# A change to a kernel

A Trainium2 kernel in raw Bass. Each change is traced through the code before it is run; then its result is given, and at the end why.

## The inputs

From the reference program:

~~~python
D_MODEL = 1024
BATCH = 1
SEQ = 256
DEPTH = 2
MLA_HEADS = 8
MLA_NOPE = 64
MLA_ROPE = 32
MLA_QK = MLA_NOPE + MLA_ROPE
MLA_V = 64
Q_LORA = 384
KV_LORA = 256
ROPE_THETA = 10000.0
Q_BLOCK = 128
MLA_WIDTH = MLA_HEADS * MLA_V
HG_HEADS = 4
HG_DK = 128
HG_DV = 128
HG_CHUNK = 32
HG_KW = HG_HEADS * HG_DK
HG_WIDTH = HG_HEADS * HG_DV
D_FF = -(-8 * D_MODEL // (3 * 256)) * 256
NORM_EPS = 1e-6
IN_SPLITS = (Q_LORA, KV_LORA, MLA_ROPE, HG_KW, HG_KW, HG_WIDTH, HG_WIDTH, D_MODEL, D_MODEL)
D_IN = sum(IN_SPLITS)
HEAD_DIM = 64
N_ATTN_HEADS = 8
N_KV_HEADS = 2
GQA_GROUP = N_ATTN_HEADS // N_KV_HEADS
ATTN_WIDTH = N_ATTN_HEADS * HEAD_DIM
KV_WIDTH = N_KV_HEADS * HEAD_DIM
ROPE_DIM = HEAD_DIM // 4
ROPE_THETA_2 = 500000.0
DILATED_PATTERNS = ((128, 1), (512, 4), (2048, 16))
ATTN_BLOCK = 128
SSM_HEAD_DIM = 64
SSM_HEADS = 16
SSM_INNER = SSM_HEADS * SSM_HEAD_DIM
SSM_GROUPS = 2
D_STATE = 128
CONV_WIDTH = 4
CHUNK = 128
CONV_CH = SSM_INNER + 2 * SSM_GROUPS * D_STATE
def setup_inputs(seed=0):
    out = dict(first_inputs(seed))
    for name, value in second_inputs(seed + 1).items():
        if name != "x":
            out[name + "_2"] = value
    return out
def setup_inputs(seed=0):
    import zlib
    import numpy as np
    out = dict(_drawn_inputs(seed))
    spreads = {}
    factors = {'mla_norm_cq': 8.0,
     'mla_norm_ckv': 8.0,
     'mla_q_norm': 8.0,
     'mla_k_norm': 8.0,
     'hg_out_norm': 3.833,
     'conv_b_2': 5.426,
     'ssm_norm_2': 14.013,
     'norm_ffn_2': 3.865,
     'final_norm_2': 8.146}
    for name, (base, spread) in spreads.items():
        noise = np.random.default_rng([zlib.crc32(name.encode()), seed]).standard_normal(out[name].shape)
        drawn = base * np.exp(spread * noise) if base else spread * noise
        out[name] = __import__('jax').numpy.asarray(drawn.astype(out[name].dtype))
    for name, factor in factors.items():
        out[name] = (out[name] * factor).astype(out[name].dtype)
    return out
~~~

## The kernel

This version passes the check below. Parts that the changes do not touch are left out, as marked.

~~~python
import math
from contextlib import ExitStack
import numpy as np
import concourse.bass as bass
from concourse import mybir
F32 = mybir.dt.float32
F32R = mybir.dt.float32r
I32 = mybir.dt.int32
U8 = mybir.dt.uint8
ALU = mybir.AluOpType
ACT = mybir.ActivationFunctionType
AX = mybir.AxisListType
P = 128
T = 256
NT = T // P
D = 1024
KD = D // P
DEPTH = 2
FF = 2816
FW = 256
FSTEPS = FF // FW
RING = 6
SLOT = 1024
QL, KVL, RA = 384, 256, 32
HA, NOPE, DQK, DV = 8, 64, 96, 64
# ... lines 26 to 28 left out
HB, HKV, DB = 8, 2, 64
RB = 16
SH, SP, SI, SN = 16, 64, 1024, 128
# ... lines 32 to 34 left out
XD = XBC + SH
# ... lines 36 to 45 left out
        self.k, self.layer = 0, None
    def begin(self, layer):
        self.layer = layer
    def mark(self, name=None):
        self.k += 1
        if name is not None:
            self.table[self.layer, name] = self.k
        return self.sem, 1
# ... lines 54 to 59 left out
    def at(self, layer, name):
        return self.sem, (self.old[layer, name] if self.old else 1)
    def now(self, layer):
        return self.sem, self.k
class Chunk:
    def __init__(self, name, weight, rows, col, ncols, nk, ktiles, stat, tile0, wide=False):
        self.name, self.weight, self.rows, self.col, self.ncols = name, weight, rows, col, ncols
        self.ktiles, self.stat, self.tile0, self.wide = ktiles, stat, tile0, wide
        self.slots = [(k, min(nk, ktiles - k)) for k in range(0, ktiles, nk)]
def plan_a():
    ch = {}
    def add(*args, **kw):
        ch[args[0]] = Chunk(*args, **kw)
# ... lines 73 to 112 left out
def plan_b():
    ch = {}
    def add(*args, **kw):
        ch[args[0]] = Chunk(*args, **kw)
    for i in range(3):
        add(f"qkv{i}", "w_in_2", D, 256 * i, 256, 4, KD, "h", 0)
    for i in range(4):
        add(f"xd{i}", "w_in_2", D, 1792 + 388 * i, 388, 2, KD, "h", 0)
    for i in range(2):
# ... lines 122 to 135 stand in the diff
    return ch, plan
class Order:
    def __init__(self, chunks, plan):
        self.chunks, self.plan = chunks, plan
        self.slot_no, self.turn, self.before, self.pair, self.pair_turn = {}, {}, {}, {}, {}
# ... lines 141 to 156 left out
        self.slots = self.ffn0 + 6 * FSTEPS
# ... lines 158 to 171 left out
CH_A, PLAN_A = plan_a()
CH_B, PLAN_B = plan_b()
ORD = (Order(CH_A, PLAN_A), Order(CH_B, PLAN_B))
READ_A = {"hq": ("act", "hq.t1"), "hf": ("act", "hf.t1"), "hi": ("act", "hi.t1"), "hg": ("act", "hg.t1")}
READ_A.update({f"{n}{i}": ("act", f"{n}{i}.t1") for n in ("mla", "uq", "ukv") for i in range(2)})
READ_A.update({f"gate{i}": ("act", f"gate{i}.t1") for i in range(4)})
READ_A.update({f"{n}{i}": ("dve", f"{n}{i}.t1") for n in ("pa", "pb", "wo") for i in range(2)})
READ_B = {f"qkv{i}": ("act", f"qkv{i}.t1") for i in range(3)}
# ... lines 180 to 203 stand in the diff
BASE, SLOTS = {}, []
for _layer in LAYERS:
    BASE[_layer] = len(SLOTS)
    SLOTS += [(_layer, _s) for _s in range(ORD[_layer[0]].slots)]
# ... lines 208 to 213 left out
def build(nc, A, out, table):
    ctx = ExitStack()
    with ctx:
        def sb(name, shape, dt=F32):
            return ctx.enter_context(nc.sbuf_tensor(name, shape, dt))
        def sem(name):
            return ctx.enter_context(nc.semaphore(name))
# ... lines 221 to 227 left out
        w_lo = sb("w_lo", [P, RING, SLOT], F32R)
# ... lines 229 to 239 left out
        ssm = sb("ssm", [P, 352])
        rows = sb("rows", [P, P])
        conv = sb("conv", [P, 60])
        arena = sb("arena", [P, 26112])
        acc = [ctx.enter_context(nc.psum_tensor(f"acc{i}", [P, 512], F32)) for i in range(4)]
        misc = [ctx.enter_context(nc.psum_tensor(f"misc{i}", [P, 512], F32)) for i in range(4)]
        ident = const[:, C_ID:C_ID + P]
        tri = const[:, C_TRI:C_TRI + P]
        stat = {"h": (h_hi, h_lo), "st": (st_hi, st_lo)}
        def carve(at, *shape):
            v = arena[:, at:at + int(np.prod(shape))]
            names = "abcd"[:len(shape)]
            if len(shape) == 1:
                return v
            return v.rearrange(f"p ({' '.join(names)}) -> p {' '.join(names)}",
                               **{c: s for c, s in zip(names[1:], shape[1:])})
# ... lines 256 to 260 left out
        X = carve(4096, 2, 1024)
# ... lines 262 to 267 left out
        AT = carve(22528, HG, 3, P)
        sq = carve(14336, 2, 16, DQK)
        hdump = carve(14336, NT, HG, DK)
        zqkv = carve(4096, NT, 768)
        xd = carve(5632, NT, XD)
# ... lines 273 to 279 stand in the diff
        ys = carve(2048, NT, SI)
        qkT = (carve(14336, 16, T), carve(10784, HB + HKV, T))
        va = (carve(13312, NT, HA, DV), zqkv[:, :, 640:768].rearrange("p t (h d) -> p t h d", h=HKV))
        Sx = (carve(24064, 2, 512), carve(22852, 2, 512))
        PTx = (carve(25088, 2, 512), carve(23876, 2, 512))
        att = (carve(6144, NT, 512), carve(21828, NT, 512))
        oh = carve(7168, NT, 512)
        rope = (carve(24064, 4, 16, 16), carve(24900, 4, NT * 10, 8))
        prm = ssm[:, 0:48]
        dt_u, dt_m, dt_v, dt_a = (ssm[:, 48 + 32 * i:80 + 32 * i] for i in range(4))
        ea = ssm[:, 176:192]
        cs = ssm[:, 192:240]
        ncx = ssm[:, 240:256]
        cosb, sinb, angs = ssm[:, 256:272], ssm[:, 272:288], ssm[:, 288:304]
        turns_, wrap = ssm[:, 304:320], ssm[:, 320:336]
        posf = ssm[:, 336:338]
        posi = sb("posi", [P, NT], I32)
        PE, AC, DV_, PO = (Progress(nc, ctx, n, table) for n in
# ... lines 298 to 301 left out
        landed = [sem(f"weights_landed{r}") for r in range(RING)]
# ... lines 303 to 308 left out
        def par_at(layer):
            block, l = layer
            return par_in, l * PARS[block] + (DEPTH * PARS[0] if block else 0) + PARS[block]
# ... lines 312 to 319 left out
        def bc(ap, shape):
            return ap.to_broadcast(shape)
# ... lines 322 to 408 left out
        def _(pe):
            def product(dst, st, k, t, rhs_hi, rhs_lo, first, last):
                hi, lo = st
                cols = slice(t * P, (t + 1) * P)
# ... lines 413 to 419 left out
            def run_slot(layer, name, i):
# ... lines 421 to 423 left out
                k0, nk = c.slots[i]
# ... lines 425 to 438 left out
                for kk in range(nk):
                    k = k0 + kk
                    if name == "qkv0" and k == 2:
                        shared(layer, "nT2")
                        shared(layer, "nT3")
# ... lines 444 to 450 stand in the diff
                        for half in range(2 if c.wide else 1):
                            n = 512 if c.wide else c.ncols
# ... lines 453 to 459 stand in the diff
                o = ORD[block]
                u = o.turn[name]
                if u >= 4:
# ... lines 463 to 468 left out
            def transposes(layer, name, blocks, n=P):
# ... lines 470 to 472 left out
                tr.then_inc(*PE.mark(name))
            def scores(layer, g):
# ... lines 475 to 479 left out
                for i, hd in enumerate(heads):
                    mm = pe.matmul(b[:, i * keys:(i + 1) * keys], qk[0:d, hd, nq * P:(nq + 1) * P],
                                   qk[0:d, HB + hd // group, 0:keys], start=True, stop=True)
                mm.then_inc(*PE.mark(f"S{g}"))
            def weigh(layer, g):
# ... lines 485 to 489 left out
                heads, nk = (range(4 * g, 4 * g + 4), 1) if g < 2 else (range(2 * g - 4, 2 * g - 2), 2)
                for i, hd in enumerate(heads):
                    for k in range(nk):
                        at = (i * nk + k) * P
                        mm = pe.matmul(b[:, i * 64:(i + 1) * 64], pt[:, at:at + P],
# ... lines 495 to 531 left out
            def shared_a(layer, name, kind, i):
# ... lines 533 to 560 left out
                elif name == "GX":
                    pe.wait_ge(*DV_.at(layer, "X8"))
                    b = bank_of(layer, name)
                    for hd in range(HG):
                        mm = pe.matmul(b[:, hd * P:(hd + 1) * P], X[:, 0, hd * T:hd * T + P],
                                       X[:, 0, hd * T + P:hd * T + T], start=True, stop=True)
                    mm.then_inc(*PE.mark(name))
                elif kind == "oH":
# ... lines 569 to 572 left out
                    for hd in range(HG):
                        cols = slice(hd * P, (hd + 1) * P)
                        if i == 0:
                            mm = pe.matmul(b[:, cols], AT[:, hd, 0, :], vh[:, 0, cols], start=True, stop=True)
                        else:
                            pe.matmul(b[:, cols], AT[:, hd, 2, :], vh[:, 0, cols], start=True, stop=False)
                            mm = pe.matmul(b[:, cols], AT[:, hd, 1, :], vh[:, 1, cols], start=False, stop=True)
                    mm.then_inc(*PE.mark(name))
# ... lines 581 to 591 left out
            def shared_b(layer, name, kind, i):
                if kind == "cvT":
                    pe.wait_ge(*par_at(layer))
                    b = bank_of(layer, name)
                    pe.transpose(b[:, 0:P], rows[:, :], ident).then_inc(*PE.mark(name))
                elif kind == "qkT":
                    if i == 0:
                        pe.wait_ge(*DV_.at(layer, "qk"))
# ... lines 600 to 607 stand in the diff
                    pe.wait_ge(*AC.at(layer, f"conv_silu{i % 2}"))
                    t, half = i // 2, i % 2
                    transposes(layer, name, [cv[:, 4 * half + k, t * P:(t + 1) * P] for k in range(4)])
                elif kind == "cb":
# ... lines 612 to 614 left out
                    pe.matmul(b[:, T:T + P], cv[:, 8 + i, P:T], cv[:, 10 + i, P:T], start=True, stop=True)\
                        .then_inc(*PE.mark(name))
                elif name == "cs":
# ... lines 618 to 621 left out
                    pe.matmul(b[:, 32:48], bc(tri[:, P - 1:P], [P, P]), dt_a[:, 0:16], start=True, stop=True)\
                        .then_inc(*PE.mark(name))
                elif kind == "cr":
                    b = bank_of(layer, name)
                    for n, (hd, t) in enumerate((hd, t) for hd in (2 * i, 2 * i + 1) for t in range(NT)):
                        a = dt_a[:, 16 * t + hd:16 * t + hd + 1]
                        mm = pe.matmul(b[:, n * P:(n + 1) * P], bc(a, [P, P]), tri, start=True, stop=True)
# ... lines 629 to 643 stand in the diff
                    transposes(layer, name, [ys[:, t, k * P:(k + 1) * P] for k in (2 * i, 2 * i + 1)
                                             for t in range(NT)])
                else:
                    raise ValueError(name)
            def feed_forward(layer):
                o = ORD[layer[0]]
                base = BASE[layer] + o.ffn0
                def gate_up(g, i, behind, between=None):
                    pe.wait_ge(*DV_.at(layer, behind))
                    banks = acc[0:2] if i == 0 else misc[2:4]
                    for q in range(4):
# ... lines 655 to 662 left out
                        for kk in range(2):
                            for t in range(NT):
                                at = kk * 512
                                mm = product(banks[t][:, :], stat["h"], 2 * q + kk, t,
# ... lines 667 to 669 left out
                        mm.then_inc(*PE.slot("used", g + q))
                def turn(i):
# ... lines 672 to 677 left out
                def half_down(g, i, half, tiles=range(NT)):
                    for t in tiles:
                        at = half * 512
                        mm = product(acc[2 * half + t][:, :], stat["st"], (g - base) % 2 + (2 if i == 10 else 0), t,
# ... lines 682 to 736 left out
        def _(act):
            split = [0]
            def split_until(layer, n):
                n = min(BASE[layer] + n, TOTAL)
                for g in range(split[0], n):
                    act.wait_ge(*landed_at(g))
                    if g >= RING:
                        act.wait_ge(*PE.of("used", g - RING))
                    w = words(g)
                    act.activation(w_hi[:, g % RING, 0:w], w_raw[:, g % RING, 0:w], ACT.Copy)\
                        .then_inc(*AC.slot("hi", g))
                split[0] = max(split[0], n)
            def wait_bank(layer, name):
                split_until(layer, ORD[layer[0]].before["misc", name] + LOOK)
                act.wait_ge(*PE.at(layer, name))
                return misc[ORD[layer[0]].turn[name] % 4]
# ... lines 753 to 759 left out
            def operand(layer, name):
                where, tile, n, scale = OPERANDS[layer[0]][name]
                b = wait_bank(layer, name)
                dst = stat[where][0][:, tile:tile + n, :].rearrange("p k t -> p (k t)")
                act.activation(dst, b[:, 0:n * T], ACT.Copy, scale=scale).then_inc(*AC.mark(f"hi.{name}"))
# ... lines 765 to 784 left out
            def softmax(layer, g, scale):
                block = layer[0]
                split_until(layer, ORD[block].before["misc", f"S{g}"] + LOOK)
                act.wait_ge(*DV_.at(layer, f"S{g}"))
                n, keys = (4, P) if g < 2 else (2, T)
                for i in range(n):
                    v = Sx[block][:, g % 2, i * keys:(i + 1) * keys]
                    c = (g % 4) * 4 + i
                    e = act.activation(v, v, ACT.Exp, scale=scale, bias=small[:, 144 + c:145 + c],
                                       accum_out=small[:, 160 + c:161 + c])
                    e.then_inc(*AC.mark(f"p{g}"))
            def turned_weights(layer, g):
                b = wait_bank(layer, f"PT{g}")
                if g >= 2:
                    act.wait_ge(*PE.at(layer, f"O{g - 2}"))
                act.activation(PTx[layer[0]][:, g % 2, :], b[:, :], ACT.Copy).then_inc(*AC.mark(f"PT{g}"))
# ... lines 801 to 828 left out
            def copy_product(layer, name, dst, func=ACT.Copy, rms=None):
                banks = wait_product(layer, name)
                n = ORD[layer[0]].chunks[name].ncols
                for t in range(NT):
                    scale = 1.0 if rms is None else inv(layer, rms, t)
                    act.activation(dst(t), banks[t][:, 0:n], func, scale=scale).then_inc(*AC.mark(f"{name}.t{t}"))
# ... lines 835 to 927 left out
            def body_b(layer):
                sc = float(DB) ** -0.5
                act.wait_ge(*par_at(layer))
# ... lines 931 to 934 left out
                act.wait_ge(*PO.at(layer, "r.nT"))
                for i in range(3):
                    copy_product(layer, f"qkv{i}", lambda t: zqkv[:, t, 256 * i:256 * i + 256], rms="x")
                for i in range(5):
                    b = wait_bank(layer, f"qkT{i}")
                    act.activation(qkT[1][0:DB, 2 * i:2 * i + 2, :].rearrange("p h t -> p (h t)"), b[0:DB, :],
                                   ACT.Copy).then_inc(*AC.mark(f"qkT{i}"))
                def mixed(i):
                    copy_product(layer, f"xd{i}", lambda t: xd[:, t, 388 * i:388 * i + 388], rms="x")
# ... lines 944 to 993 stand in the diff
                        c = M_HG + 2 * g + t
# ... lines 995 to 1024 stand in the diff
                feed_forward(layer)
            act.wait_ge(shifted, 1)
            act.activation(lbw[:, 0:8], lbw[:, 0:8], ACT.Exp).then_inc(lb_exp, 1)
# ... lines 1028 to 1040 left out
        def _(dve):
            split = [0]
            def split_until(layer, n):
                n = min(BASE[layer] + n, TOTAL)
                for g in range(split[0], n):
                    dve.wait_ge(*AC.of("hi", g))
                    w = words(g)
                    dve.tensor_tensor(w_lo[:, g % RING, 0:w], w_raw[:, g % RING, 0:w],
                                      w_hi[:, g % RING, 0:w].bitcast(F32), ALU.subtract)\
                        .then_inc(*DV_.slot("lo", g))
                split[0] = max(split[0], n)
            def wait_bank(layer, name):
                split_until(layer, ORD[layer[0]].before["misc", name] + LOOK)
                dve.wait_ge(*PE.at(layer, name))
                return misc[ORD[layer[0]].turn[name] % 4]
# ... lines 1056 to 1062 left out
            def operand(layer, name):
                where, tile, n, scale = OPERANDS[layer[0]][name]
                split_until(layer, ORD[layer[0]].before["misc", name] + LOOK)
                dve.wait_ge(*AC.at(layer, f"hi.{name}"))
                b = misc[ORD[layer[0]].turn[name] % 4]
                hi, lo = (s[:, tile:tile + n, :].rearrange("p k t -> p (k t)") for s in stat[where])
                dve.scalar_tensor_tensor(out=lo, in0=b[:, 0:n * T], scalar=scale, in1=hi.bitcast(F32),
                                         op0=ALU.mult, op1=ALU.subtract).then_inc(*DV_.mark(name))
# ... lines 1071 to 1097 left out
            def weighed(layer, g):
                block = layer[0]
                n, c = (4 if g < 2 else 2), (g % 4) * 4
                dve.wait_ge(*AC.at(layer, f"p{g}"))
                dve.reciprocal(small[:, 176 + c:176 + c + n], small[:, 160 + c:160 + c + n]).then_inc(*DV_.mark())
                b = wait_bank(layer, f"O{g}")
                dve.wait_ge(*DV_.now(layer))
                t, h0 = (0, 4 * g) if g < 2 else (1, 2 * g - 4)
                dst = att[block][:, t, h0 * 64:(h0 + n) * 64].rearrange("p (h d) -> p h d", h=n)
                r = small[:, 176 + c:176 + c + n].rearrange("p (h a) -> p h a", a=1)
                dve.tensor_tensor(dst, b[:, 0:n * 64].rearrange("p (h d) -> p h d", h=n), bc(r, [P, n, 64]), ALU.mult)\
                    .then_inc(*DV_.mark(f"O{g}"))
# ... lines 1110 to 1169 left out
            def body_a(layer):
# ... lines 1171 to 1287 left out
                for i in range(2):
                    banks = wait_product(layer, f"wo{i}")
# ... lines 1290 to 1293 left out
            def body_b(layer):
                sc = float(DB) ** -0.5
                dve.wait_ge(*par_at(layer))
                for i in range(1, 4):
                    norm_operand(layer, f"nT{i}")
                dve.memset(xc[:, :, 0:TAPS - 1], 0.0).then_inc(*DV_.mark("pad"))
                b = wait_bank(layer, "cvT0")
                dve.tensor_copy(conv[:, 0:48], b[:, 0:48]).then_inc(*DV_.mark("cvT0"))
                b = wait_bank(layer, "cvT1")
                dve.tensor_copy(conv[:, 48:60], b[:, 48:60]).then_inc(*DV_.mark("cvT1"))
                split_until(layer, ORD[1].chunk_end("qkv2") + LOOK)
                dve.wait_ge(*AC.at(layer, "qkv2.t1"))
                qk = zqkv[:, :, 0:640].rearrange("p t (h d) -> p t h d", h=10)
                cos, sin = (bc(v.rearrange("p (t a d) -> p t a d", t=NT, a=1), [P, NT, 10, 8]) for v in (cosb, sinb))
                dve.wait_ge(trig, 2)
                rotate(layer, qk[:, :, :, 0:8], qk[:, :, :, 8:16], cos, sin,
                       [rope[1][:, i, :, :].rearrange("p (t h) d -> p t h d", t=NT) for i in range(4)], "qk")
# ... lines 1311 to 1400 stand in the diff
                    dve.wait_ge(*PO.at(layer, f"r.s{g}"))
                    for t in range(NT):
                        c = RS + M_HG + 2 * g + t
                        v = ys[:, t, 512 * g:512 * g + 512]
# ... lines 1405 to 1433 stand in the diff
                for i in range(4):
                    norm_operand(layer, f"mT{i}")
                feed_forward(layer)
# ... lines 1437 to 1453 left out
            dve.tensor_tensor(lbw[:, 4:8], lbw[:, 4:8], lbw[:, 8:12], ALU.subtract).then_inc(shifted, 1)
# ... lines 1455 to 1497 left out
        def _(pool):
# ... lines 1499 to 1514 left out
            def body_a(layer):
                pool.wait_ge(*AC.at(layer, "ms.nT"))
                inverse_rms(layer, M_X, 2, None, 0)
                pool.wait_ge(*PO.now(layer))
                pool.tensor_tensor(small[:, RS + M_H:RS + M_H + 2], small[:, RS + M_X:RS + M_X + 2],
                                   halves[:, 0:2], ALU.mult).then_inc(*PO.mark("r.nT"))
                pool.wait_ge(*AC.at(layer, "ms.c"))
                inverse_rms(layer, M_CQ, 4, "r.c", 0)
                pool.wait_ge(*par_at(layer))
                for t in range(NT):
# ... lines 1525 to 1527 left out
                    pool.tensor_tensor(v, v, bc(g, [P, HG, DK]), ALU.mult).then_inc(*PO.mark("sgg"))
# ... lines 1529 to 1537 left out
                    inverse_rms(layer, c, 4, f"r.h{t}", 0)
                pool.wait_ge(*AC.at(layer, "ms.mT"))
                inverse_rms(layer, M_Y, 2, "r.mT", 0)
# ... lines 1541 to 1554 stand in the diff
                inverse_rms(layer, M_Y, 2, "r.mT", 1)
            pool.wait_ge(exponent, 1)
# ... lines 1557 to 1560 left out
            for t in range(NT):
                r = small[:, RS + t:RS + t + 1]
                pool.wait_ge(fin_ms, t + 1)
                pool.tensor_tensor(r, small[:, t:t + 1], epsilons[:, 16:17], ALU.add).then_inc(fin_r, 1)
# ... lines 1565 to 1573 left out
    for tile, at, keys in ((0, 0, P), (1, P, T)):
# ... lines 1575 to 1599 left out
def program(nc, arrays, table):
    A = {name: nc.dram_tensor(f"in_{name}", a.shape, mybir.dt.from_np(a.dtype), kind="ExternalInput").ap()
# ... lines 1602 to 1622 left out
~~~

## The check

Each version is built for the chip and then run in the instruction-level simulator with its race detector on. The run must end, and the outputs must be finite and agree with the reference within bounds. A version can fail by a data race, a semaphore race, a deadlock, NaN or inf, wrong values, a read of memory that it has not written, or a refusal by the build. The simulator fills memory that was never written with NaN and refuses most reads of bytes that still belong to an earlier tile.

## Change 1, to the kernel above

~~~diff
--- before.py
+++ after.py
@@ -122,14 +122,15 @@
         add(f"z{i}", "w_in_2", D, 768 + 512 * i, 512, 2, KD, "h", 0)
     for i in range(2):
         add(f"wo{i}", "w_out_2", 1536, 512 * i, 512, 2, 12, "mix", 0)
+        ch[f"wo{i}"].slots = [(k, 2) for k in (0, 2, 8, 10, 4, 6)]
     def whole(n):
         return [("slot", n, i) for i in range(len(ch[n].slots))]
     order = """
-        nT0 nT1 qkv0 nT2 nT3 qkv0 qkv1 qkv1 cvT0 cvT1 qkv2 qkv2 xd0 xd0 qkT0 qkT1 qkT2 qkT3 qkT4 xd0 S0 S1 xd0
-        xd1 PT0 S2 xd1 xT0 O0 PT1 S3 xd1 O1 PT2 S4 xd1 xd2 O2 PT3 S5 xd2 xT1 O3 PT4 xd2 xT2 O4 PT5 xd2 O5
-        xd3 attT0 attT1 xd3 xT3 xd3 xd3 z0 xT4 xT5 z0 z0 xsT0 xsT1 xsT2 xsT3 z0 z1 cb0 cb1 cs cr0 cr1
-        z1 y0 cr2 z1 y1 cr3 z1 y2 cr4 wo0 y3 cr5 wo0 y4 cr6 wo1 y5 cr7 ssT0 ssT1 wo1 y6 y7 wo0 wo0 wo1
-        ssT2 ssT3 wo1 wo0 wo0 wo1 mT0 mT1 wo1 mT2 mT3"""
+        nT0 nT1 qkv0 nT2 nT3 qkv0 qkv1 qkv1 cvT0 cvT1 qkv2 qkv2 xd3 xd3 qkT0 qkT1 qkT2 qkT3 qkT4 xd3 S0 S1 xd3
+        xd2 PT0 S2 xd2 xT5 O0 PT1 S3 xd2 O1 PT2 S4 xd2 xd1 O2 PT3 S5 xd1 xT4 O3 PT4 cs xd1 O4 PT5 xd1 O5
+        xd0 attT0 attT1 cr4 xd0 xT3 cr5 xT2 xd0 cr6 xd0 cb0 cb1 z1 xT1 xT0 z1 xsT1 xsT3 z1 z1 y4 cr7
+        z0 y5 cr0 xsT0 xsT2 z0 y6 cr1 z0 y7 cr2 z0 wo0 y0 cr3 wo0 y1 ssT2 ssT3 wo1 y2 wo1 y3
+        wo0 wo0 wo1 ssT0 ssT1 wo1 wo0 wo0 wo1 mT0 mT1 wo1 mT2 mT3"""
     slots = {n: whole(n) for n in ch}
     plan = [slots[n].pop(0) if n in ch else ("misc", n) for n in order.split()]
     assert not any(slots.values())
@@ -180,24 +181,25 @@
 READ_B.update({f"xd{i}": ("act", f"xd{i}.t1") for i in range(4)})
 READ_B.update({f"z{i}": ("act", f"z{i}.t1") for i in range(2)})
 READ_B.update({f"wo{i}": ("dve", f"wo{i}.t1") for i in range(2)})
-ACT_READS = ("hqT", "hfT", "qkT", "PT", "GX", "xT", "cr")
+ACT_READS = ("hqT", "hfT", "qkT", "PT", "GX", "xT", "xsT", "cr")
+PAIRS = (4, 5, 6, 7, 0, 1, 2, 3)
 def reader(block, name):
     if block == 0 and name.startswith("oH"):
         return "dve", name
-    return ("act" if name.startswith(ACT_READS) else "dve"), name
+    return ("act", f"xs{name[3:]}") if name.startswith("xsT") else ("act" if name.startswith(ACT_READS) else "dve", name)
 OPERANDS = (
     {"cT0": ("st", 0, 2, 1.0), "cT1": ("st", 2, 2, 1.0), "cT2": ("st", 4, 1, 1.0),
      "attT0": ("st", 0, 2, 1.0), "attT1": ("st", 2, 2, 1.0),
      "hgT0": ("h", 4, 2, 0.5), "hgT1": ("h", 6, 2, 0.5),
      **{f"yT{i}": ("h", 2 * i, 2, 0.5) for i in range(4)}},
     {"attT0": ("st", 0, 2, 1.0), "attT1": ("st", 2, 2, 1.0),
-     **{f"ssT{i}": ("h", 2 * i, 2, 1.0) for i in range(4)}},
+     **{f"ssT{i}": ("h", (2 * i + 4) % KD, 2, 1.0) for i in range(4)}},
 )
 NEEDS = (
     {**{("mla0", i): f"nT{i}" for i in range(4)}, ("uq0", 0): "cT1", ("ukv0", 0): "cT2", ("pa0", 0): "attT1",
      ("pb0", 0): "hgT1", **{("wo0", i): f"yT{i}" for i in range(4)}},
-    {("wo0", 0): "attT1", ("wo0", 2): "ssT1",
-     ("wo0", 4): "ssT3"},
+    {("wo0", 0): "attT1", ("wo0", 2): "ssT3",
+     ("wo0", 4): "ssT1"},
 )
 LOOK = RING - 1
 LAYERS = [(block, l) for block in range(2) for l in range(DEPTH)]
@@ -273,7 +275,6 @@
         xs = carve(5632, NT, SI)
         zs = carve(8736, NT, SI)
         xc = carve(13344, 12, T + TAPS - 1)
-        xdt = carve(13344, NT, SI)
         cv = carve(16452, 12, T)
         cbm = carve(19524, 2, 384)
         Ex = (carve(20292, 2, 384), carve(21060, 2, 384), carve(22852, 2, 384))
@@ -444,7 +445,7 @@
                     if name == "qkv0" and k % 2 == 0:
                         pe.wait_ge(*DV_.at(layer, f"nT{k // 2}"))
                     if c.stat == "mix":
-                        st, tile = (stat["st"], k) if k < 4 else (stat["h"], k - 4)
+                        st, tile = (stat["st"], k) if k < 4 else (stat["h"], k % KD)
                     else:
                         st, tile = stat[c.stat], c.tile0 + k
                     for t in range(NT):
@@ -453,7 +454,8 @@
                             at = kk * c.ncols + half * 512
                             bank = 2 * (half if c.wide else o.pair[name]) + t
                             mm = product(acc[bank][:, 0:n], st, tile, t, w_hi[:, g % RING, at:at + n],
-                                         w_lo[:, g % RING, at:at + n], k == 0, k == c.ktiles - 1)
+                                         w_lo[:, g % RING, at:at + n], i == 0 and kk == 0,
+                                         i == len(c.slots) - 1 and kk == nk - 1)
                 mm.then_inc(*PE.slot("used", g))
             def bank_of(layer, name):
                 block = layer[0]
@@ -600,8 +602,7 @@
                     transposes(layer, name, [zqkv[:, t, hd * DB:hd * DB + DQK] for hd in (2 * i, 2 * i + 1)
                                              for t in range(NT)], DQK)
                 elif kind == "xT":
-                    if i != 2:
-                        pe.wait_ge(*AC.at(layer, f"xd{(0, 1, 1, 2, 3, 3)[i]}.t1"))
+                    pe.wait_ge(*AC.at(layer, f"xd{(0, 0, 1, 1, 2, 3)[i]}.t1"))
                     transposes(layer, name, [xd[:, t, k * P:(k + 1) * P] for k in (2 * i, 2 * i + 1)
                                              for t in range(NT)])
                 elif kind == "xsT":
@@ -629,15 +630,17 @@
                     mm.then_inc(*PE.mark(name))
                 elif kind == "y":
                     pe.wait_ge(*DV_.at(layer, f"M{i}"))
+                    if i in (0, 4):
+                        pe.wait_ge(*AC.at(layer, f"xs{2 + i // 4}"))
                     b = bank_of(layer, name)
                     for u in range(2):
                         hd = 2 * i + u
-                        E = Ex[i % 3][:, u, :]
+                        E = Ex[PAIRS.index(i) % 3][:, u, :]
                         cols = slice(hd * SP, (hd + 1) * SP)
-                        pe.matmul(b[:, u * SP:(u + 1) * SP], E[:, 0:P], xdt[:, 0, cols], start=True, stop=True)
+                        pe.matmul(b[:, u * SP:(u + 1) * SP], E[:, 0:P], xs[:, 0, cols], start=True, stop=True)
                         at = P + u * SP
-                        pe.matmul(b[:, at:at + SP], E[:, P:2 * P], xdt[:, 0, cols], start=True, stop=False)
-                        mm = pe.matmul(b[:, at:at + SP], E[:, 2 * P:3 * P], xdt[:, 1, cols], start=False, stop=True)
+                        pe.matmul(b[:, at:at + SP], E[:, P:2 * P], xs[:, 0, cols], start=True, stop=False)
+                        mm = pe.matmul(b[:, at:at + SP], E[:, 2 * P:3 * P], xs[:, 1, cols], start=False, stop=True)
                     mm.then_inc(*PE.mark(name))
                 elif kind == "ssT":
                     pe.wait_ge(*DV_.at(layer, f"ys{i // 2}"))
@@ -944,50 +947,22 @@
                 def channels(i):
                     b = wait_bank(layer, f"xT{i}")
                     act.activation(xc[:, 2 * i:2 * i + 2, TAPS - 1:], b[:, :].rearrange("p (k t) -> p k t", k=2),
-                                   ACT.Copy).then_inc(*AC.mark(f"xT{i}"))
+                                   ACT.Copy).then_inc(*AC.mark())
+                    if i == 5:
+                        act.wait_ge(*DV_.at(layer, "cvT1"))
+                    for k in (2 * i, 2 * i + 1):
+                        act.activation(cv[:, k, :], b[:, (k % 2) * T:(k % 2 + 1) * T], ACT.Identity,
+                                       scale=conv[:, 36 + k:37 + k], bias=conv[:, 48 + k:49 + k])\
+                            .then_inc(*AC.mark(f"xT{i}"))
                 def conv_silu(g):
-                    act.wait_ge(*DV_.at(layer, f"conv{2 * g + 1}"))
+                    act.wait_ge(*DV_.at(layer, f"conv{2 * g}"))
                     act.activation(cv[:, 4 * g:4 * g + 4, :], cv[:, 4 * g:4 * g + 4, :], ACT.Silu)\
                         .then_inc(*AC.mark(f"conv_silu{g}"))
-                softmax(layer, 0, sc)
-                softmax(layer, 1, sc)
-                mixed(0)
-                act.wait_ge(*DV_.at(layer, "pad"))
-                turned_weights(layer, 0)
-                softmax(layer, 2, sc)
-                channels(0)
-                turned_weights(layer, 1)
-                softmax(layer, 3, sc)
-                turned_weights(layer, 2)
-                softmax(layer, 4, sc)
-                mixed(1)
-                turned_weights(layer, 3)
-                softmax(layer, 5, sc)
-                channels(1)
-                turned_weights(layer, 4)
-                channels(2)
-                turned_weights(layer, 5)
-                mixed(2)
-                operand(layer, "attT0")
-                operand(layer, "attT1")
-                channels(3)
-                mixed(3)
-                channels(4)
-                channels(5)
-                act.wait_ge(*DV_.at(layer, "dt_u"))
-                act.activation(dt_v, dt_v, ACT.Exp).then_inc(*AC.mark())
-                act.activation(ea, prm[:, 16:32], ACT.Exp).then_inc(*AC.mark())
-                act.wait_ge(*AC.now(layer))
-                act.activation(dt_v, dt_v, ACT.Ln, bias=1.0).then_inc(*AC.mark("dt_ln"))
-                conv_silu(0)
-                conv_silu(1)
-                for i in range(4):
+                def turned_states(i):
                     t, half = i // 2, i % 2
                     b = wait_bank(layer, f"xsT{i}")
                     act.activation(xs[:, t, 512 * half:512 * half + 512], b[:, :], ACT.Copy)\
                         .then_inc(*AC.mark(f"xs{i}"))
-                conv_silu(2)
-                copy_product(layer, "z0", lambda t: zs[:, t, 0:512], ACT.Silu, "x")
                 def group_squares(g):
                     act.wait_ge(*DV_.at(layer, f"ysz{g}"))
                     for t in range(NT):
@@ -995,30 +970,80 @@
                         act.activation(zs[:, t, 512 * g:512 * g + 512], ys[:, t, 512 * g:512 * g + 512], ACT.Square,
                                        scale=(SI // 2) ** -0.5,
                                        accum_out=small[:, c:c + 1]).then_inc(*AC.mark(f"ms.s{g}"))
-                for hp in range(SH // 2):
-                    if hp == 4:
-                        copy_product(layer, "z1", lambda t: zs[:, t, 512:1024], rms="x")
+                def decays(hp):
+                    j = PAIRS.index(hp)
                     b = wait_bank(layer, f"cr{hp}")
                     act.wait_ge(*DV_.at(layer, f"cr{hp}"))
-                    E = Ex[hp % 3]
+                    E = Ex[j % 3]
                     for u in range(2):
+                        hd = 2 * hp + u
                         act.activation(E[:, u, P:2 * P], b[:, (2 * u + 1) * P:(2 * u + 2) * P], ACT.Exp,
-                                       bias=ncx[:, 2 * hp + u:2 * hp + u + 1]).then_inc(*AC.mark(f"cr{hp}"))
-                    both = E.rearrange("p u (b t) -> p u b t", b=3)
-                    for c in (0, 2):
-                        act.activation(both[:, :, c, :], both[:, :, c, :], ACT.Exp).then_inc(*AC.mark(f"ex{hp}"))
-                    if hp == 5:
-                        split_until(layer, ORD[1].before["misc", "cr6"] + LOOK)
-                        group_squares(0)
+                                       bias=ncx[:, hd:hd + 1]).then_inc(*AC.mark(f"cr{hp}"))
+                    for u in range(2):
+                        hd = 2 * hp + u
+                        for part, bias in ((0, dt_v[:, hd:hd + 1]), (2, dt_v[:, 16 + hd:17 + hd])):
+                            v = E[:, u, part * P:(part + 1) * P]
+                            act.activation(v, v, ACT.Exp, bias=bias).then_inc(*AC.mark(f"ex{hp}"))
+                softmax(layer, 0, sc)
+                softmax(layer, 1, sc)
+                mixed(3)
+                act.wait_ge(*DV_.at(layer, "pad"))
+                turned_weights(layer, 0)
+                softmax(layer, 2, sc)
+                channels(5)
+                turned_weights(layer, 1)
+                softmax(layer, 3, sc)
+                turned_weights(layer, 2)
+                softmax(layer, 4, sc)
+                mixed(2)
+                turned_weights(layer, 3)
+                softmax(layer, 5, sc)
+                act.wait_ge(*DV_.at(layer, "dt_u"))
+                act.activation(dt_v, dt_v, ACT.Exp).then_inc(*AC.mark())
+                act.activation(ea, prm[:, 16:32], ACT.Exp).then_inc(*AC.mark())
+                act.wait_ge(*AC.now(layer))
+                act.activation(dt_v, dt_v, ACT.Ln, bias=1.0).then_inc(*AC.mark("dt_ln"))
+                channels(4)
+                act.wait_ge(*DV_.at(layer, "dt"))
+                act.activation(dt_v, dt_m, ACT.Ln).then_inc(*AC.mark("log_dt"))
+                turned_weights(layer, 4)
+                turned_weights(layer, 5)
+                mixed(1)
+                operand(layer, "attT0")
+                operand(layer, "attT1")
+                decays(4)
+                channels(3)
+                decays(5)
+                channels(2)
+                decays(6)
+                mixed(0)
+                conv_silu(2)
+                channels(1)
+                channels(0)
+                conv_silu(1)
+                turned_states(1)
+                turned_states(3)
+                conv_silu(0)
+                copy_product(layer, "z1", lambda t: zs[:, t, 512:1024], ACT.Silu, "x")
+                decays(7)
+                decays(0)
+                turned_states(0)
+                turned_states(2)
+                decays(1)
+                split_until(layer, ORD[1].before["misc", "cr2"] + LOOK)
+                group_squares(1)
+                decays(2)
+                copy_product(layer, "z0", lambda t: zs[:, t, 0:512], rms="x")
+                decays(3)
+                operand(layer, "ssT2")
+                operand(layer, "ssT3")
+                split_until(layer, ORD[1].before["misc", "y3"] + LOOK)
+                act.wait_ge(*AC.at(layer, "z0.t1"))
+                for t in range(NT):
+                    act.activation(zs[:, t, 0:512], zs[:, t, 0:512], ACT.Silu).then_inc(*AC.mark("z0_silu"))
+                group_squares(0)
                 operand(layer, "ssT0")
                 operand(layer, "ssT1")
-                split_until(layer, ORD[1].before["misc", f"y{SH // 2 - 1}"] + LOOK)
-                act.wait_ge(*AC.at(layer, "z1.t1"))
-                for t in range(NT):
-                    act.activation(zs[:, t, 512:1024], zs[:, t, 512:1024], ACT.Silu).then_inc(*AC.mark("z1_silu"))
-                group_squares(1)
-                operand(layer, "ssT2")
-                operand(layer, "ssT3")
                 for i in range(4):
                     norm_operand(layer, f"mT{i}")
                 squares(layer, "mT")
@@ -1311,90 +1336,93 @@
                 def convolve(i):
                     split_until(layer, ORD[1].before["misc", f"xT{i}"] + LOOK)
                     dve.wait_ge(*AC.at(layer, f"xT{i}"))
-                    for k in (2 * i, 2 * i + 1):
-                        dve.tensor_scalar(cv[:, k, :], xc[:, k, 3:3 + T], conv[:, 36 + k:37 + k],
-                                          conv[:, 48 + k:49 + k], ALU.mult, ALU.add).then_inc(*DV_.mark())
                     for tap in range(3):
-                        dve.wait_ge(*DV_.now(layer))
+                        if tap:
+                            dve.wait_ge(*DV_.now(layer))
                         for k in (2 * i, 2 * i + 1):
                             dve.scalar_tensor_tensor(out=cv[:, k, :], in0=xc[:, k, tap:tap + T],
                                                      scalar=conv[:, 12 * tap + k:12 * tap + k + 1],
                                                      in1=cv[:, k, :], op0=ALU.mult, op1=ALU.add)\
                                 .then_inc(*DV_.mark(f"conv{i}"))
+                def exponents(hp):
+                    j = PAIRS.index(hp)
+                    b = wait_bank(layer, f"cr{hp}")
+                    if j >= 3:
+                        dve.wait_ge(*PE.at(layer, f"y{PAIRS[j - 3]}"))
+                    diagonal = Ex[j % 3].rearrange("p u (b t) -> p u b t", b=3)[:, :, 0:3:2, :]
+                    own = cs[:, 0:32].rearrange("p (t h a) -> p h t a", t=NT, a=1)[:, 2 * hp:2 * hp + 2, :, :]
+                    dve.tensor_tensor(diagonal, b[:, :].rearrange("p (u t q) -> p u t q", u=2, t=NT),
+                                      bc(own, [P, 2, NT, P]), ALU.min).then_inc(*DV_.mark(f"cr{hp}"))
                 row_max(layer, 0, sc)
                 row_max(layer, 1, sc)
-                row_max(layer, 2, sc)
-                weighed(layer, 0)
-                row_max(layer, 3, sc)
-                convolve(0)
-                weighed(layer, 1)
-                row_max(layer, 4, sc)
-                weighed(layer, 2)
-                row_max(layer, 5, sc)
-                weighed(layer, 3)
-                convolve(1)
-                weighed(layer, 4)
-                weighed(layer, 5)
-                operand(layer, "attT0")
-                operand(layer, "attT1")
-                convolve(2)
-                convolve(3)
                 split_until(layer, ORD[1].chunk_end("xd3") + LOOK)
                 dve.wait_ge(*AC.at(layer, "xd3.t1"))
                 v3 = [v.rearrange("p (t h) -> p t h", t=NT) for v in (dt_u, dt_m, dt_v, dt_a)]
                 one_row = prm[:, 0:16].rearrange("p (a h) -> p a h", a=1)
                 dve.tensor_tensor(v3[0], xd[:, :, XBC:XD], bc(one_row, [P, NT, 16]), ALU.add).then_inc(*DV_.mark())
                 dve.wait_ge(*DV_.now(layer))
-                dve.tensor_scalar(dt_m, dt_u, 0.0, None, ALU.max).then_inc(*DV_.mark())
                 dve.tensor_scalar(dt_a, dt_u, -1.0, None, ALU.mult).then_inc(*DV_.mark())
                 dve.wait_ge(*DV_.now(layer))
                 dve.tensor_tensor(dt_v, dt_u, dt_a, ALU.min).then_inc(*DV_.mark("dt_u"))
-                convolve(4)
+                row_max(layer, 2, sc)
+                weighed(layer, 0)
+                row_max(layer, 3, sc)
+                convolve(5)
+                weighed(layer, 1)
+                row_max(layer, 4, sc)
+                weighed(layer, 2)
+                row_max(layer, 5, sc)
+                weighed(layer, 3)
                 dve.wait_ge(*AC.at(layer, "dt_ln"))
-                dve.tensor_tensor(dt_m, dt_m, dt_v, ALU.add).then_inc(*DV_.mark("dt"))
+                dve.scalar_tensor_tensor(out=dt_m, in0=dt_u, scalar=1e-37, in1=dt_v, op0=ALU.max, op1=ALU.add)\
+                    .then_inc(*DV_.mark("dt"))
                 dve.wait_ge(*DV_.now(layer))
                 ea3 = bc(ea.rearrange("p (a h) -> p a h", a=1), [P, NT, 16])
                 dve.scalar_tensor_tensor(out=v3[3], in0=v3[1], scalar=-1.0, in1=ea3, op0=ALU.mult, op1=ALU.mult)\
                     .then_inc(*DV_.mark("dt_a"))
-                convolve(5)
-                for i in range(4):
-                    t, half = i // 2, i % 2
-                    split_until(layer, ORD[1].before["misc", f"xsT{i}"] + LOOK)
-                    dve.wait_ge(*AC.at(layer, f"xs{i}"))
-                    b = misc[ORD[1].turn[f"xsT{i}"] % 4]
-                    r = dt_m[:, 16 * t + 8 * half:16 * t + 8 * half + 8].rearrange("p (h a) -> p h a", a=1)
-                    dve.tensor_tensor(xdt[:, t, 512 * half:512 * half + 512].rearrange("p (h d) -> p h d", h=8),
-                                      b[:, :].rearrange("p (h d) -> p h d", h=8), bc(r, [P, 8, SP]), ALU.mult)\
-                        .then_inc(*DV_.mark(f"xsT{i}"))
+                convolve(4)
+                weighed(layer, 4)
+                b = wait_bank(layer, "cs")
+                dve.tensor_copy(cs, b[:, 0:48]).then_inc(*DV_.mark("cs"))
+                dve.wait_ge(*AC.at(layer, "log_dt"))
+                dve.wait_ge(*DV_.now(layer))
+                dve.tensor_tensor(dt_v, dt_v, cs[:, 0:32], ALU.subtract).then_inc(*DV_.mark())
+                dve.wait_ge(*DV_.now(layer))
+                dve.tensor_tensor(ncx, dt_v[:, 0:16], cs[:, 32:48], ALU.add).then_inc(*DV_.mark())
+                weighed(layer, 5)
+                operand(layer, "attT0")
+                operand(layer, "attT1")
+                split_until(layer, ORD[1].before["misc", "cr4"] + LOOK)
+                dve.wait_ge(*DV_.now(layer))
+                exponents(4)
+                convolve(3)
+                exponents(5)
+                convolve(2)
+                exponents(6)
                 for g in range(2):
                     b = wait_bank(layer, f"cb{g}")
                     dve.tensor_tensor(cbm[:, g, 0:P], b[:, 0:P], tri, ALU.mult).then_inc(*DV_.mark())
                     dve.tensor_copy(cbm[:, g, P:2 * P], b[:, P:2 * P]).then_inc(*DV_.mark())
                     dve.tensor_tensor(cbm[:, g, 2 * P:3 * P], b[:, 2 * P:3 * P], tri, ALU.mult)\
                         .then_inc(*DV_.mark(f"cb{g}"))
-                b = wait_bank(layer, "cs")
-                dve.tensor_copy(cs, b[:, 0:48]).then_inc(*DV_.mark("cs"))
-                dve.wait_ge(*DV_.now(layer))
-                dve.tensor_tensor(ncx, cs[:, 32:48], cs[:, 0:16], ALU.subtract).then_inc(*DV_.mark())
                 def head_pair_out(hp):
                     b = wait_bank(layer, f"y{hp}")
-                    cols = slice(2 * hp * SP, (2 * hp + 2) * SP)
-                    dve.tensor_tensor(ys[:, :, cols], b[:, 0:T].rearrange("p (t c) -> p t c", t=NT), xs[:, :, cols],
-                                      ALU.add).then_inc(*DV_.mark(f"y{hp}"))
-                def exponents(hp):
-                    b = wait_bank(layer, f"cr{hp}")
-                    if hp >= 3:
-                        dve.wait_ge(*PE.at(layer, f"y{hp - 3}"))
                     for u in range(2):
                         hd = 2 * hp + u
-                        for t in range(NT):
-                            dve.tensor_scalar(Ex[hp % 3][:, u, 2 * t * P:(2 * t + 1) * P],
-                                              b[:, (2 * u + t) * P:(2 * u + t + 1) * P],
-                                              cs[:, 16 * t + hd:16 * t + hd + 1], 0.0, ALU.subtract, ALU.min)\
-                                .then_inc(*DV_.mark(f"cr{hp}"))
+                        cols = slice(hd * SP, (hd + 1) * SP)
+                        src = b[:, 0:T].rearrange("p (t c) -> p t c", t=NT)[:, :, u * SP:(u + 1) * SP]
+                        dve.scalar_tensor_tensor(out=ys[:, :, cols], in0=xs[:, :, cols],
+                                                 scalar=prm[:, 32 + hd:33 + hd], in1=src, op0=ALU.mult, op1=ALU.add)\
+                            .then_inc(*DV_.mark(f"y{hp}"))
+                def weighted_decays(hp):
+                    E = Ex[PAIRS.index(hp) % 3]
+                    dve.wait_ge(*AC.at(layer, f"ex{hp}"))
+                    dve.wait_ge(*DV_.at(layer, f"cb{hp // 4}"))
+                    g = cbm[:, hp // 4, :].rearrange("p (a k) -> p a k", a=1)
+                    dve.tensor_tensor(E, E, bc(g, [P, 2, 384]), ALU.mult).then_inc(*DV_.mark(f"M{hp}"))
                 def times_silu(g):
                     dve.wait_ge(*DV_.now(layer))
-                    dve.wait_ge(*AC.at(layer, ("z0.t1", "z1_silu")[g]))
+                    dve.wait_ge(*AC.at(layer, ("z0_silu", "z1.t1")[g]))
                     v, z = (u[:, :, 512 * g:512 * g + 512] for u in (ys, zs))
                     dve.tensor_tensor(v, v, z, ALU.mult).then_inc(*DV_.mark(f"ysz{g}"))
                 def normalised(g):
@@ -1405,29 +1433,37 @@
                         dve.scalar_tensor_tensor(out=v, in0=v, scalar=small[:, c:c + 1],
                                                  in1=gains[:, G_SSM + 512 * g:G_SSM + 512 * g + 512],
                                                  op0=ALU.mult, op1=ALU.mult).then_inc(*DV_.mark(f"ys{g}"))
+                convolve(1)
+                weighted_decays(4)
+                convolve(0)
+                weighted_decays(5)
+                weighted_decays(6)
+                exponents(7)
+                head_pair_out(4)
+                weighted_decays(7)
                 exponents(0)
-                dve.wait_ge(*PO.at(layer, "xsd"))
-                for hp in range(SH // 2):
-                    if hp + 1 < SH // 2:
-                        exponents(hp + 1)
-                    dve.wait_ge(*AC.at(layer, f"ex{hp}"))
-                    g = cbm[:, hp // 4, :].rearrange("p (a k) -> p a k", a=1)
-                    dve.tensor_tensor(Ex[hp % 3], Ex[hp % 3], bc(g, [P, 2, 384]), ALU.mult)\
-                        .then_inc(*DV_.mark(f"M{hp}"))
-                    if hp >= 1 and hp < SH // 2 - 1:
-                        head_pair_out(hp - 1)
-                    if hp == 4:
-                        times_silu(0)
-                    if hp == 5:
-                        normalised(0)
+                head_pair_out(5)
+                weighted_decays(0)
+                exponents(1)
+                head_pair_out(6)
+                weighted_decays(1)
+                head_pair_out(7)
+                times_silu(1)
+                exponents(2)
+                weighted_decays(2)
+                normalised(1)
+                exponents(3)
+                head_pair_out(0)
+                weighted_decays(3)
+                head_pair_out(1)
+                operand(layer, "ssT2")
+                operand(layer, "ssT3")
+                head_pair_out(2)
+                head_pair_out(3)
+                times_silu(0)
+                normalised(0)
                 operand(layer, "ssT0")
                 operand(layer, "ssT1")
-                head_pair_out(SH // 2 - 2)
-                head_pair_out(SH // 2 - 1)
-                times_silu(1)
-                normalised(1)
-                operand(layer, "ssT2")
-                operand(layer, "ssT3")
                 for i in range(2):
                     banks = wait_product(layer, f"wo{i}")
                     residual(layer, [(i, t, banks[t]) for t in range(NT)], [f"wo{i}.t{t}" for t in range(NT)])
@@ -1541,14 +1577,7 @@
             def body_b(layer):
                 pool.wait_ge(*AC.at(layer, "ms.nT"))
                 inverse_rms(layer, M_X, 2, "r.nT", 1)
-                pool.wait_ge(*par_at(layer))
-                for i in range(4):
-                    t, half = i // 2, i % 2
-                    pool.wait_ge(*AC.at(layer, f"xs{i}"))
-                    v = xs[:, t, 512 * half:512 * half + 512].rearrange("p (h d) -> p h d", h=8)
-                    dsk = prm[:, 32 + 8 * half:40 + 8 * half].rearrange("p (h a) -> p h a", a=1)
-                    pool.tensor_tensor(v, v, bc(dsk, [P, 8, SP]), ALU.mult).then_inc(*PO.mark("xsd"))
-                for g in range(2):
+                for g in (1, 0):
                     pool.wait_ge(*AC.at(layer, f"ms.s{g}"))
                     inverse_rms(layer, M_HG + 2 * g, 2, f"r.s{g}", 1)
                 pool.wait_ge(*AC.at(layer, "ms.mT"))
~~~

### Trace

1. The hunks in order.
- Plan B: `wo0`/`wo1` slots become k = 0, 2, 8, 10, 4, 6; the `xd`, `z`, `xT`, `cr` and `y` order is mostly reversed.
- Tables: the `xsT` reader becomes ACT `xs{i}`, `PAIRS` appears, and `ssT` h tiles and `NEEDS` change.
- Carve: `xdt` goes.
- `run_slot`: h tile is `k % KD`; start/stop come from slot position.
- PE: `xT` waits, a `y` wait on `xs`, `Ex` index by `PAIRS`, rhs `xs`.
- ACT: `channels` also writes `cv`; `decays` has log-dt biases; body reordered.
- DVE: `convolve` loses its first stage and first wait; `exponents` uses min; dt chain and `head_pair_out` change; body reordered.
- Pool: the D-skip product goes; groups run (1, 0).

2. Do the plan counts satisfy `assert not any(slots.values())`? `xd3`, `xd2`, `xd1`, `xd0`, `z1` and `z0` appear 4 times each; `wo0` and `wo1` 6 times each, matching six slots. It holds.

3. Do wo's K tiles meet the right operands? `ssT2` goes to h tile (4+4)%8 = 0 and k=8 gives 8%8 = 0; k=10 gives 2 (`ssT3`); k=4 gives 4 (`ssT0`); k=6 gives 6 (`ssT1`). wo slot 2 needs `ssT3` and slot 4 needs `ssT1`; both stand earlier in the plan, for wo1 too. Start is true only at i=0, kk=0 and stop only at i=5, kk=1, so accumulation opens and closes once. ssT2 overwrites h tiles 0-1 after the last z0 matmul in PE order. After `mT0 mT1` (tiles 0-3) the remaining wo1 slot is k=6, reading tiles 6-7, so that overlap closes.

4. Do the `xT` waits cover their columns, with xd made in order 3, 2, 1, 0? xT1 spans 256-511 (xd0, xd1) and waits for xd0, the later. xT2 is inside xd1. xT3 spans 768-1023 (xd1, xd2) and waits for xd1. xT4 spans 1024-1279 (xd2, xd3) and waits for xd2. xT5 is xd3. The dt columns from 1536 lie in xd3, and DVE waits for `xd3.t1`. All are covered.

5. `cv` now starts on ACT: `conv[:, 36 + k]` times the bank plus `conv[:, 48 + k]`, equal to the old tap 3 on `xc[..., 3:3+T]`. ACT waits for `cvT1` inside channels(5), its first call, before the `cv` activations. The mark `xT{i}` ends on the last read, so both the bank's reuse and DVE's read wait for it. Is tap 0 unsafe without a wait, given DVE's own `pad` and `conv` writes? The Trainium skill's VectorE page says a same-engine read-after-write is not safe by order alone. The `dve.wait_ge(*DV_.now(layer))` in the dt chain precedes convolve(5) and covers both. Later taps keep their wait. `conv_silu(g)` waits for conv{2g}; DVE runs 5, 4, 3, 2, 1, 0, so the even one is last of each pair.

6. The dt chain: DVE writes u, -u and -|u|; ACT waits for `dt_u`, does Exp, waits for itself, then Ln(1+.). DVE makes `dt_m` = max(u, 1e-37) + that, at least 1e-37, so ACT's Ln gives at least about -85.2. ACT overwrites `dt_v` with the Ln of `dt_m` only after `dt`. DVE waits for `log_dt` and `now`, then subtracts cs. `ncx` = log dt - cs + total. No infinity arises.

7. The decays: the diagonal is min(cs_q, cs_k) with bias log dt_k - cs_k, giving dt_k·exp(min(cs_q-cs_k, 0)). The middle is exp(cs_q + total - cs_k + log dt_k). So dt has moved from `xdt` into E, and y uses raw `xs`. `ys` = xs·D + y uses `prm[:, 32+hd]`, replacing Pool's product. Rounding log dt - cs costs an absolute error of about half an ulp of cs, comparable with cs's own rounding. The bounds are not printed, so small risk remains.

8. Shapes: the diagonal view is [P,2,2,128] with free strides 384, 256, 1; `own` has 1, 16, 0; the bank has 256, 128, 1. That is three free dims each, the rank `rotate` uses, with one PSUM input. `head_pair_out` also has one PSUM input. Both are DVE, which may read PSUM.

9. `Ex` reuse: the order is 4, 5, 6, 7, 0, 1, 2, 3. exponents(7) has j=3 and waits for y4; exponents(1), j=5, waits for y6; exponents(3), j=7, waits for y0. ACT writes the middle only after `cr{hp}`, inheriting these. Ex[2] at 22852-23620 lies over Sx at 22852-23876: exponents(6) waits for PE cr6, after PT5's transpose reads. Ex[1] ends at 21828 where `att` starts.

10. `xs` at 5632-7680 lies over xd (5632-8736). ACT's first xs write waits for xsT1, after xT0, the last xd transpose; ACT passed `dt_u` after DVE's xd read. y4 waits for xs3, which follows xs1; y0 waits for xs2, which follows xs0. Heads 8-15 use columns 512 up, and heads 0-7 the others.

11. Bank turns, four apart: xT5=15, O1=19, cs=28, attT0=32, cr4=34, cr5=36, cr6=38, cb0=39, xsT1=43, y4=45, cr7=46, y5=47, cr0=48, xsT0=49, xsT2=50, y6=51, cr1=52, y7=53, cr2=54, y0=55, cr3=56, ssT3=59, y3=61. Does an early part lock? cs needs `dt_a`, which needs `dt_ln` after softmax(5); S5 and O3 both precede cs on PE. attT0 waits for DVE's cs copy, which precedes its operand. Closed.

12. The middle: cb0 needs conv_silu2 after mixed(0), and all four xd0 slots precede cb0. xsT0 waits for y4's read; DVE reaches head_pair_out(4) through exponents(7), needing only cr7 and y4. xsT2 waits for ACT's decays(7), not held by later PE work. decays(0) needs exponents(0), needing cr0 and y5, both before xsT0. y6 waits for head_pair_out(5), which follows exponents(0). No cycle.

13. The end: cr3 waits for cr1's reader; exponents(3) needs y0, whose turn needs y6's read, done earlier. ssT2 needs `ys1`: times_silu(1), group_squares(1), Pool `r.s1`, normalised(1). ACT squares before decays(2), while DVE multiplies before exponents(2); Pool takes g=1 first, so nothing locks. ssT3 waits for head_pair_out(0) and y3 for head_pair_out(1), both before DVE's operands. y2 waits for decays(3), after the z0 copy.

14. Weight ring: is a slot unsplit while DVE waits in convolve(0)? `before["misc","xT0"] + 5` reaches z1's three later slots and two of z0; PE needs one z0 slot before y5. ACT's z1 split needs `used` and raw slots only up to six back, which DVE has split. Enough.

15. Removed waits: Pool's `par_at` and `xs` waits go with the product they served. Bodies of the `cb` and `cs` waits and of the parameter DMA's gate are left out. The old plan too ran `cb` on freshly activated `cv`, and `cs` still precedes every `cr`. DVE's last `prm` read, head_pair_out(3), precedes its `gains` read in normalised(0), but whether the gate covers it is not shown.

16. Weighing: no printed line yields a race, cycle or wrong index. The riskiest new access is `xs` as direct matmul operand over old xd bytes, closed by `pe.wait_ge(*AC.at(layer, f"xs{2 + i // 4}"))` and ACT's wait for xsT1. What remains is the unseen parameter gate and log-domain rounding. The forecast is a pass.

Verdict before the run: it passes the check (chance of passing: 83 in 100).

### Result

The version passed the check. It also gave the right result on a Trainium2 chip.

## Why change 1 passed

A near version produced NaN or inf:

~~~text
NonfiniteError: dt.float32@misc2_set+256:[[512, 128], [1, 128]]_acted has 10 nonfinite elements, 0.06103515625%
~~~

From that version to this one (the hunks that bear on the fault; 4 others are left out):

~~~diff
--- before.py
+++ after.py
@@ -974,15 +974,15 @@
                     j = PAIRS.index(hp)
                     b = wait_bank(layer, f"cr{hp}")
-                    if j == 0:
-                        act.wait_ge(*DV_.at(layer, "cs"))
-                    if j >= 3:
-                        act.wait_ge(*PE.at(layer, f"y{PAIRS[j - 3]}"))
+                    act.wait_ge(*DV_.at(layer, f"cr{hp}"))
                     E = Ex[j % 3]
                     for u in range(2):
                         hd = 2 * hp + u
-                        for part, src, bias in ((0, 2 * u, shift[:, hd:hd + 1]), (1, 2 * u + 1, ncx[:, hd:hd + 1]),
-                                                (2, 2 * u + 1, shift[:, 16 + hd:17 + hd])):
-                            act.activation(E[:, u, part * P:(part + 1) * P], b[:, src * P:(src + 1) * P], ACT.Exp,
-                                           bias=bias).then_inc(*AC.mark(f"cr{hp}"))
+                        act.activation(E[:, u, P:2 * P], b[:, (2 * u + 1) * P:(2 * u + 2) * P], ACT.Exp,
+                                       bias=ncx[:, hd:hd + 1]).then_inc(*AC.mark(f"cr{hp}"))
+                    for u in range(2):
+                        hd = 2 * hp + u
+                        for part, bias in ((0, dt_v[:, hd:hd + 1]), (2, dt_v[:, 16 + hd:17 + hd])):
+                            v = E[:, u, part * P:(part + 1) * P]
+                            act.activation(v, v, ACT.Exp, bias=bias).then_inc(*AC.mark(f"ex{hp}"))
                 softmax(layer, 0, sc)
                 softmax(layer, 1, sc)
@@ -1345,4 +1345,13 @@
                                                      in1=cv[:, k, :], op0=ALU.mult, op1=ALU.add)\
                                 .then_inc(*DV_.mark(f"conv{i}"))
+                def exponents(hp):
+                    j = PAIRS.index(hp)
+                    b = wait_bank(layer, f"cr{hp}")
+                    if j >= 3:
+                        dve.wait_ge(*PE.at(layer, f"y{PAIRS[j - 3]}"))
+                    diagonal = Ex[j % 3].rearrange("p u (b t) -> p u b t", b=3)[:, :, 0:3:2, :]
+                    own = cs[:, 0:32].rearrange("p (t h a) -> p h t a", t=NT, a=1)[:, 2 * hp:2 * hp + 2, :, :]
+                    dve.tensor_tensor(diagonal, b[:, :].rearrange("p (u t q) -> p u t q", u=2, t=NT),
+                                      bc(own, [P, 2, NT, P]), ALU.min).then_inc(*DV_.mark(f"cr{hp}"))
                 row_max(layer, 0, sc)
                 row_max(layer, 1, sc)
@@ -1375,13 +1384,20 @@
                 weighed(layer, 4)
                 b = wait_bank(layer, "cs")
+                dve.tensor_copy(cs, b[:, 0:48]).then_inc(*DV_.mark("cs"))
                 dve.wait_ge(*AC.at(layer, "log_dt"))
-                dve.tensor_tensor(shift, dt_v, b[:, 0:32], ALU.subtract).then_inc(*DV_.mark())
                 dve.wait_ge(*DV_.now(layer))
-                dve.tensor_tensor(ncx, shift[:, 0:16], b[:, 32:48], ALU.add).then_inc(*DV_.mark("cs"))
+                dve.tensor_tensor(dt_v, dt_v, cs[:, 0:32], ALU.subtract).then_inc(*DV_.mark())
+                dve.wait_ge(*DV_.now(layer))
+                dve.tensor_tensor(ncx, dt_v[:, 0:16], cs[:, 32:48], ALU.add).then_inc(*DV_.mark())
                 weighed(layer, 5)
                 operand(layer, "attT0")
                 operand(layer, "attT1")
+                split_until(layer, ORD[1].before["misc", "cr4"] + LOOK)
+                dve.wait_ge(*DV_.now(layer))
+                exponents(4)
                 convolve(3)
+                exponents(5)
                 convolve(2)
+                exponents(6)
                 for g in range(2):
                     b = wait_bank(layer, f"cb{g}")
@@ -1401,9 +1417,8 @@
                 def weighted_decays(hp):
                     E = Ex[PAIRS.index(hp) % 3]
-                    dve.wait_ge(*AC.at(layer, f"cr{hp}"))
+                    dve.wait_ge(*AC.at(layer, f"ex{hp}"))
                     dve.wait_ge(*DV_.at(layer, f"cb{hp // 4}"))
                     g = cbm[:, hp // 4, :].rearrange("p (a k) -> p a k", a=1)
-                    dve.scalar_tensor_tensor(out=E, in0=E, scalar=3.0e38, in1=bc(g, [P, 2, 384]), op0=ALU.min,
-                                             op1=ALU.mult).then_inc(*DV_.mark(f"M{hp}"))
+                    dve.tensor_tensor(E, E, bc(g, [P, 2, 384]), ALU.mult).then_inc(*DV_.mark(f"M{hp}"))
                 def times_silu(g):
                     dve.wait_ge(*DV_.now(layer))
~~~

The easiest place to break is the diagonal decay above the causal line. Column q of a `cr` bank holds cs_q. Where q < k, cs_q - cs_k is positive, because `dt_a` is dt times a negative factor, and its exponential can overflow. The `tri` mask in `cbm` comes only later, and masking does not undo an inf: inf times 0 is NaN.

The passing code bounds the exponent first. `exponents` writes min(cs_q, cs_k) through `ALU.min`. `decays` then adds the bias log dt_k - cs_k, so each diagonal entry is at most about dt_k.

The near version applied `ACT.Exp` straight to the bank with `shift` as bias and clamped afterwards, with `scalar=3.0e38` and `op0=ALU.min`. Its message names 128 columns from 256 of `misc2`: `src` = 2, so part 0 with u = 1. Ten of 16384 elements were nonfinite, which is the printed 0.061%. The message does not name the head pair.

The clamp came after the value that the check rejects. That a nonfinite value on the way fails is the check's rule. The overflow follows from the code. Whether the clamp would have given right results on a chip was not run.

The trace in hindsight. The forecast was right. Step 7 holds the decisive fact, "dt_k·exp(min(cs_q-cs_k, 0))", but treats it as algebra and asks only about rounding. It never says that the unclamped exponent overflows where q < k. Step 6's "No infinity arises" covers only the dt chain. Step 16 names `xs` as the riskiest access, while the near version's run points at the exponent. The result settles the log-domain rounding doubt of step 7 and the parameter-gate doubt of step 15 for this run. Step 15 rested on left-out lines for that gate, and step 14 ended on a loose "Enough" for the weight ring.

To carry over. When a masked decay is rewritten as exponentials of differences of running sums, check that the exponent is bounded before `ACT.Exp` in the masked half too, since a clamp or mask after it comes too late for a check on nonfinite values.
